# A change to a kernel

A Trainium2 kernel in Tile. Each change is traced through the code before it is run; then its result is given, and at the end why.

## The inputs

From the reference program:

~~~python
D_MODEL = 2048
BATCH = 1
SEQ = 256
DEPTH = 1
MEM_LEN = 256
RMS_EPS = 1e-6
MLSTM_HEADS = 4
MLSTM_WIDTH = D_MODEL // 2
MLSTM_V_DIM = MLSTM_WIDTH // MLSTM_HEADS
MLSTM_QK_DIM = MLSTM_V_DIM // 2
MLSTM_QK_WIDTH = MLSTM_HEADS * MLSTM_QK_DIM
MLSTM_CHUNK = 64
GATE_SOFTCAP = 15.0
RWKV_WIDTH = D_MODEL // 2
RWKV_HEAD = 64
RWKV_HEADS = RWKV_WIDTH // RWKV_HEAD
RWKV_DECAY_RANK = 64
RWKV_A_RANK = 64
RWKV_GATE_RANK = 160
RWKV_GN_EPS = 64e-5
MLSTM_COLS = (MLSTM_QK_WIDTH, MLSTM_QK_WIDTH, MLSTM_WIDTH, MLSTM_WIDTH, MLSTM_HEADS, MLSTM_HEADS)
RWKV_COLS = (RWKV_WIDTH, RWKV_WIDTH, RWKV_WIDTH, RWKV_DECAY_RANK, RWKV_A_RANK, RWKV_GATE_RANK)
MLSTM_TOTAL = sum(MLSTM_COLS)
RWKV_TOTAL = sum(RWKV_COLS)
GATE_TOTAL = 2 * D_MODEL
IN_COLS = MLSTM_TOTAL + RWKV_TOTAL + GATE_TOTAL
XATTN_HEADS = 4
XATTN_HEAD_DIM = 128
XATTN_WIDTH = XATTN_HEADS * XATTN_HEAD_DIM
D_FF = 4 * D_MODEL
CONV_WIDTH = 3
kernel_name = "hybrid_mlstm_rwkv7_gated_xattn_convffn"
~~~

The reference program's inputs, by name, type and shape:

~~~text
x: float32 [1, 256, 2048]
mem: float32 [1, 256, 2048]
mix_pre_norm: float32 [1, 2048]
w_in: float32 [1, 2048, 10536]
mlstm_b_i: float32 [1, 4]
mlstm_b_f: float32 [1, 4]
mlstm_head_norm: float32 [1, 1024]
rwkv_mu: float32 [1, 3360]
rwkv_w0: float32 [1, 1024]
rwkv_w_up: float32 [1, 64, 1024]
rwkv_a0: float32 [1, 1024]
rwkv_a_up: float32 [1, 64, 1024]
rwkv_g_up: float32 [1, 160, 1024]
rwkv_k_k: float32 [1, 1024]
rwkv_k_a: float32 [1, 1024]
rwkv_r_k: float32 [1, 16, 64]
rwkv_ln_g: float32 [1, 1024]
rwkv_ln_b: float32 [1, 1024]
w_branch_a: float32 [1, 1024, 2048]
w_branch_b: float32 [1, 1024, 2048]
w_mix_out: float32 [1, 2048, 2048]
mix_post_norm: float32 [1, 2048]
xattn_pre_norm: float32 [1, 2048]
mem_norm: float32 [1, 2048]
xattn_wq: float32 [1, 2048, 512]
xattn_wkv: float32 [1, 2048, 1024]
xattn_wo: float32 [1, 512, 2048]
xattn_post_norm: float32 [1, 2048]
ffn_pre_norm: float32 [1, 2048]
ffn_w_up: float32 [1, 2048, 16384]
ffn_conv_w: float32 [1, 3, 16384]
ffn_conv_b: float32 [1, 16384]
ffn_w_down: float32 [1, 8192, 2048]
ffn_post_norm: float32 [1, 2048]
~~~

## The kernel

This version passes the check below. Parts that the changes do not touch are left out, as marked.

~~~python
import math
from contextlib import ExitStack
import numpy as np
import concourse.bass as bass
import concourse.tile as tile
from concourse import mybir
F32 = mybir.dt.float32
F32R = mybir.dt.float32r
AF = mybir.ActivationFunctionType
ALU = mybir.AluOpType
AX = mybir.AxisListType
P = 128
D = 2048
S = 256
KD = D // P
EPS = 1e-6
# ... lines 17 to 19 left out
DFF = 8192
# ... lines 21 to 38 left out
class Meter:
    def __init__(self, eng, fixed, per):
        self.eng, self.fixed, self.per, self.spent = eng, fixed, per, 0.0
# ... lines 42 to 52 left out
class Spread:
    RATE_D, RATE_A, CAP = 600.0, 820.0, 1200.0
    def __init__(self, act, dve):
        self.act, self.dve = act, dve
        self.bulk, self.back, self.chains = [], [], []
        self.cd = self.ca = 0.0
        self.tick = 0
    def _piece(self, s):
# ... lines 61 to 63 left out
        except StopIteration:
            s["done"] = True
        self.cd -= self.dve.spent - d0
        self.ca -= self.act.spent - a0
        if s["done"]:
# ... lines 69 to 71 left out
    def add(self, gen, chain=0, phase=0, back=False, ahead_of=None):
        s = {"gen": gen, "done": False, "gap": chain, "next": self.tick + phase}
        if ahead_of in self.back:
            self.back.insert(self.back.index(ahead_of), s)
        else:
            (self.chains if chain else self.back if back else self.bulk).append(s)
        return s
    def half(self):
        self.tick += 1
        self.cd = min(self.cd + self.RATE_D, self.CAP)
        self.ca = min(self.ca + self.RATE_A, self.CAP)
        for s in self.bulk[:1] + self.back[:2]:
            if self.cd > 0 and self.ca > 0 and not s["done"]:
                had = self.cd, self.ca
                self._piece(s)
                if (self.cd, self.ca) != had:
                    break
        for s in list(self.chains):
            if self.tick >= s["next"] and self.cd > -700 and self.ca > -700:
                self._piece(s)
                s["next"] = self.tick + s["gap"]
# ... lines 93 to 95 left out
    def patience(self, s, n):
        for _ in range(n):
            if s["done"]:
                break
            yield
        self.need(s)
    def need(self, s):
        while s and not s["done"]:
            if s in self.bulk:
                self._piece(self.bulk[0])
            elif s in self.back:
                self._piece(self.back[0])
            else:
                self._piece(s)
# ... lines 110 to 113 left out
def _layer(ctx, tc, nc, d, dbg):
    act, dve = Meter(nc.scalar, 200.0, 0.83), Meter(nc.vector, 70.0, 1.04)
    pool, pe, sp = nc.gpsimd, nc.tensor, nc.sync
    side = Spread(act, dve)
    cp = ctx.enter_context(tc.tile_pool(name="cp", bufs=1))
    wp = ctx.enter_context(tc.tile_pool(name="wp", bufs=4))
    mp = ctx.enter_context(tc.tile_pool(name="mp", bufs=1))
    pp = ctx.enter_context(tc.tile_pool(name="pp", bufs=4, space=bass.MemoryType.PSUM))
    def U(name, shape=None, dt=F32):
        return mp.tile(shape or [P, 8, S], dt, tag="U", bufs=7, name=name)
    def T2(name, shape=None, dt=F32):
        return mp.tile(shape or [P, 2, S], dt, tag="T2", bufs=6, name=name)
    def big(name, shape=None, dt=F32):
        return mp.tile(shape or [P, KD, S], dt, tag="big", bufs=2, name=name)
    def hT(name):
        return mp.tile([P, KD, S], F32R, tag="hT", bufs=2, name=name)
    def C(name, tag, shape=None, dt=F32):
        return mp.tile(shape or [P, S], dt, tag=tag, bufs=1, name=name)
    def small(name, shape, bufs=2):
        return mp.tile(shape, F32, tag="sm_" + name, bufs=bufs, name=name)
    def acc(name, shape=None):
        return pp.tile(shape or [P, 512], F32, tag="acc", bufs=4, name=name)
    def aux(name, shape=None):
        return pp.tile(shape or [P, 512], F32, tag="aux", bufs=4, name=name)
    def mm(out, lhsT, rhs, start=True, stop=True):
        pe.matmul(out, lhsT, rhs, start=start, stop=stop, skip_group_check=True)
    def keep_warm(n):
        q = aux("warm", [P, P])
        for _ in range(n):
            mm(q, ones.broadcast_to((P, P)), ones.broadcast_to((P, P)))
    x0 = [U("x0"), U("x1")]
    xq = [x0[c // 4][:, c % 4 * 2:c % 4 * 2 + 2] for c in range(8)]
    par = cp.tile([P, NPAR], F32, name="par")
    act.dma_start(par[:, 0:16], d["par"][:, 0:16])
    act.dma_start(par[:, 16:NPAR], d["par"][:, 16:NPAR])
    con = cp.tile([P, NCON], F32, name="con")
    up = C("up", "bg0", [P, 1024])
    def pcol(n, i=0, w=1):
        return par[:, PC[n] + i:PC[n] + i + w]
    def ccol(n, w, o=0):
        return con[:, CC[n] + o:CC[n] + o + w]
    ident = ccol("id", 128)
    E2 = [slice(0, 64), slice(64, 128)]
# ... lines 157 to 162 stand in the diff
    bf = C("bf", "ysb0", [P, P])
    pool.memset(bf, 0.0)
    for e in range(2):
        pool.memset(bf[E2[e], e * 64:e * 64 + 64], 1.0)
    pool.tensor_copy(bones, bf)
    seg = C("seg", "m1")
    pool.memset(seg, 1.0)
    pool.memset(seg[:, 0:S:64], 0.0)
    om = cp.tile([P, 27], F32, name="om")
    oka = cp.tile([P, 8], F32, name="oka")
    def rstd_of(out, ss, n, eps=EPS):
        v = small("var", [P, 8])[:, 0:out.shape[1]]
        dve.tensor_scalar(v, ss, 1.0 / n, eps, op0=ALU.mult, op1=ALU.add)
        pool.tensor_tensor(out, v, mhalf[:, 0:out.shape[1]], op=ALU.pow)
    def tables(name):
        nc.scalar.preload_act_table_set(name)
        act.spent += 1280.0
    def split(hi, lo, src):
        act.copy(hi, src)
        dve.tensor_sub(lo, src, hi)
    def split_gain(hi, lo, src, g):
        act.activation(hi, src, AF.Identity, scale=g)
        dve.scalar_tensor_tensor(lo, src, g, hi, op0=ALU.mult, op1=ALU.subtract)
    def bc(ap, n):
        return ap.unsqueeze(1).broadcast_to((ap.shape[0], n, ap.shape[1]))
    class Stat:
        def __init__(self, name, tag="ysb1", sq="au"):
            self.name, self.tag, self.sq = name, tag, sq
            self.rc = cp.tile([P, 2], F32, name=name + "_c")
            self.n = 0
            self.done = False
        def start(self):
# ... lines 195 to 223 stand in the diff
            q = aux("stb", [P, S])
            for t in range(2):
                mm(q[:, t * P:(t + 1) * P], self.rc[:, t:t + 1].broadcast_to((P, P)), ident)
            return q
        def column_of_sums(self, n=1):
            self.fold()
            for _ in range(n):
                yield
            self.column()
            self.done = False
            for _ in range(n):
                yield
            self.done = True
        def finish(self, n=2):
            yield from self.column_of_sums(n)
            self.rb = cp.tile([P, S], F32, tag="strb", bufs=1, name=self.name + "_b")
            dve.tensor_copy(self.rb, self.row())
            yield
    blocks = []
    def block(kind, srcs, xs, evac, before=None, cols=512, pool_=None, pre=None, bankwise=False, tail=0):
        blocks.append(dict(kind=kind, srcs=srcs, xs=xs, evac=evac, before=before, cols=cols,
# ... lines 245 to 253 stand in the diff
            while self.nd <= min(upto, len(self.src) - 1):
                s = self.src[self.nd]
                if self.nd < 8:
                    r = self.sm[self.nd // 4][:, self.nd % 4]
                else:
                    r = wp.tile(list(s.shape), F32, tag="raw", bufs=3, name="raw")
                sp.dma_start(r, s)
                self.raw[self.nd] = r
                self.nd += 1
        def staged(self, name, r, i):
            k, c = r.shape[1:]
            up = i - len(self.src) + 384
            o = 0
            if self.kind[i] == "fm":
                o = 16 if i % (16 if up >= 0 else 4) else 24
            w = wp.tile([P, 1024 + 128], F32R, tag=name, bufs=4, name=name)
            return w[:, o:o + k * c].rearrange("p (k c) -> p k c", k=k)
        def hi(self, upto):
            while self.ns <= min(upto, len(self.src) - 1):
                self.dma(self.ns)
                r = self.raw[self.ns]
                wh = self.staged("wh", r, self.ns)
                nc.scalar.copy(wh, r)
                self.st[self.ns] = [wh, None]
                self.ns += 1
        def first(self):
            r, wh, wl = self.raw.pop(0), self.staged("wh", self.src[0], 0), self.staged("wl", self.src[0], 0)
            nc.vector.tensor_copy(wh[:, 0], r[:, 0])
            for kj in range(2):
                x_split(0, kj)
                if kj:
                    nc.scalar.copy(wh[:, 1], r[:, 1])
                nc.vector.tensor_sub(wl[:, kj], r[:, kj], wh[:, kj])
            self.st[0] = [wh, wl]
            self.ns = self.nl = 1
        def lo(self, upto):
            self.hi(upto)
            while self.nl <= min(upto, len(self.src) - 1):
                r = self.raw.pop(self.nl)
                wl = self.staged("wl", r, self.nl)
                nc.vector.tensor_sub(wl, r, self.st[self.nl][0])
                self.st[self.nl][1] = wl
                self.nl += 1
    def tm_products(o, t, c, wx, first, last):
        wh, wl, xh, xl = wx
        t = slice(t // P * P, t // P * P + P)
        c = slice(c, c + 512)
# ... lines 301 to 329 stand in the diff
                side.half()
                side.more = lambda: feed.hi(i + 2)
                ahead = b["xs"](k)
                feed.lo(i + 3)
                feed.dma(i + 6)
                wh, wl = feed.st.pop(i)
                for kj in range(s.shape[1]):
# ... lines 337 to 350 stand in the diff
                                        first, last)
                            if len(banks) == 4 and g == 1:
                                side.half()
                    k += 1
# ... lines 355 to 360 stand in the diff
                for s in tail:
                    w = feed.st.pop(i)
                    for kj in range(s.shape[1]):
# ... lines 364 to 386 stand in the diff
    xs0 = lambda k: (hh[:, k], hl[:, k])
    st0 = Stat("st0")
    def x_split(c, j):
        split_gain(hh[:, c * 2 + j], hl[:, c * 2 + j], xq[c][:, j], pcol("mixg", c * 2 + j))
    def x_piece(c):
        for j in range(2):
            x_split(c, j)
    def x_load(c):
        sp.dma_start(xq[c], d["x"][:, c * 2:c * 2 + 2])
    def pre_sm(ci, feed):
        if ci == 0:
            keep_warm(8)
            feed.first()
            for c in range(1, 3):
                x_piece(c)
                feed.lo(c)
        if ci + 3 < 8:
            x_piece(ci + 3)
        else:
            for c in range((ci - 5) * 2, (ci - 5) * 2 + 2):
                st0.add(xq[c])
        if ci == 4:
            sp.dma_start(con, d["con"])
    def pre_r0(ci, feed):
        if ci == 0:
            sp.dma_start(up[0:64], d["w_up"])
        if ci == 1:
            sp.dma_start(up[64:128], d["a_up"])
    M, tasks = {}, {}
    flip = [0]
    def PR():
        flip[0] += 1
        if flip[0] % 2:
            M["pr"] = C("pr", "bg1", [P, 2, 2, S])
        return M["pr"][:, 1 - flip[0] % 2]
    def shiftmix(out, pr, mi, rows=slice(0, P)):
        act.activation(out[rows], pr[rows], AF.Copy, scale=om[rows, mi:mi + 1])
        dve.scalar_tensor_tensor(out[rows, 1:S], pr[rows, 0:S - 1], pcol("mu", mi)[rows], out[rows, 1:S],
                                 op0=ALU.mult, op1=ALU.add)
    def sm_evac(ps):
        dve.tensor_scalar(om, pcol("mu", 0, 27), -1.0, 1.0, op0=ALU.mult, op1=ALU.add)
        dve.tensor_scalar(oka, pcol("ka", 0, 8), -1.0, 1.0, op0=ALU.mult, op1=ALU.add)
# ... lines 429 to 431 left out
        yield from st0.finish(3)
        pr = PR()
        dve.tensor_mul(pr, ps[0], bc(st0.rb, 2))
        wa, gl = C("wa", "m0"), T2("gl")
        gl0, gl1 = gl[:, 0], gl[:, 1]
        shiftmix(wa, pr[:, 0], 24)
        shiftmix(gl0, pr[:, 1], 25)
        yield
        pr = PR()
        dve.tensor_mul(pr[:, 0], ps[1][:, 0], st0.rb)
        shiftmix(gl1, pr[:, 0], 26, slice(0, 32))
        R = [T2("rows") for _ in range(4)]
        M["rows"] = R
        tasks["gates"] = side.add(gates(), chain=1)
        act.copy(R[0][0:4, 0], pr[32:36, 0])
        act.copy(R[0][0:4, 1], pr[64:68, 0])
# ... lines 448 to 450 left out
    def sm_rest(wa, gl0, gl1):
        hid = [C("xw", "mt1", dt=F32R), C("xa", "mt0", dt=F32R)]
        uh, ul = U("uh", [P, 2, 1024], F32R), C("ul", "au0", [P, 1024], F32R)
        for i, h in enumerate(hid):
            act.copy(h[E2[i]], wa[E2[i]])
            dve.tensor_sub(h[E2[1 - i]], wa[E2[i]], h[E2[i]])
            act.copy(uh[E2[i], i], up[E2[i]])
            yield
            act.copy(uh[E2[1 - i], i], up[E2[i]])
            dve.tensor_sub(ul[E2[i]], up[E2[i]], uh[E2[i], i])
            yield
        for i, (name, bias) in enumerate((("lw", "w0"), ("at", "a0"))):
            o = M[name] = U(name)
            for p4 in range(2):
                qs = [aux("zwa", [P, 2, S]) for _ in range(2)]
                for j in range(4):
                    c = slice((p4 * 4 + j) * P, (p4 * 4 + j + 1) * P)
                    mm(qs[j // 2][:, j % 2], uh[:, i, c], hid[i], start=(j % 2 == 0), stop=False)
                for j in range(4):
                    c = slice((p4 * 4 + j) * P, (p4 * 4 + j + 1) * P)
                    mm(qs[j // 2][:, j % 2], ul[E2[i], c], hid[i][E2[i]], start=False)
                for j in range(4):
                    p = p4 * 4 + j
                    act.activation(o[:, p], qs[j // 2][:, j % 2], AF.Sigmoid, bias=pcol(bias, p))
# ... lines 475 to 480 left out
    cols = cp.tile([P, 8, 4], F32, name="cols")
# ... lines 482 to 485 left out
    def gates():
# ... lines 487 to 505 left out
        src, alt = R4[4], R4[5]
        for s_ in (1, 2, 4, 8, 16, 32):
            dve.tensor_tensor(alt[:, :, s_:64], src[:, :, s_:64], src[:, :, 0:64 - s_], op=ALU.add)
            pool.tensor_copy(alt[:, :, 0:s_], src[:, :, 0:s_])
            src, alt = alt, src
# ... lines 511 to 514 left out
        src, alt = R4[2], R4[3]
        pool.tensor_copy(src, cl4)
        yield
        for s_ in (1, 2, 4, 8, 16, 32):
            dve.tensor_tensor(alt[:, :, s_:64], src[:, :, s_:64], src[:, :, 0:64 - s_], op=ALU.max)
            pool.tensor_copy(alt[:, :, 0:s_], src[:, :, 0:s_])
            src, alt = alt, src
# ... lines 522 to 546 left out
        for _ in range(4):
# ... lines 548 to 560 left out
        for _ in range(4):
# ... lines 562 to 584 left out
    def r_evac(hf):
        def gen(ps):
            if hf == 0:
                M["rr"] = U("rr")
            for g in range(2):
                pr = PR()
# ... lines 591 to 597 left out
    def k_evac(hf):
        def gen(ps):
# ... lines 600 to 603 left out
            for g in range(2):
                pr = PR()
# ... lines 606 to 618 left out
        KR, BK, at, lw, rr = M["KR"], M["BK"], M["at"], M["lw"], M["rr"]
# ... lines 620 to 640 left out
        act.activation(ep, cum, AF.Exp, scale=DECAY)
        yield
        act.activation(nr, nr, AF.Ln)
        act.activation(nr, nr, AF.Exp, scale=-0.5)
# ... lines 645 to 655 left out
        act.activation(nr, cum, AF.Exp, scale=-DECAY)
# ... lines 657 to 669 left out
        for _ in range(3):
# ... lines 671 to 676 left out
    def inverses():
# ... lines 678 to 684 left out
        for hc in range(4):
            hf, c0 = hc // 2, hc % 2 * 2
# ... lines 687 to 722 left out
    def v_evac(hf):
        def gen(ps):
            if hf == 0:
                M["vT"], M["vt"] = U("vT"), U("vt", [P, 2, 1024])
            for g in range(2):
                p0 = hf * 4 + g * 2
                pr = PR()
# ... lines 730 to 755 left out
    def rwkv(hf):
# ... lines 757 to 766 left out
        for c in range(4):
# ... lines 768 to 777 left out
            au = C("au", f"au{hf}", [P, 2, 2, 4, 64])
# ... lines 779 to 859 left out
            sq = bg[:, 0].rearrange("p (a b) -> p a b", a=8)
# ... lines 861 to 924 left out
    def mlstm():
# ... lines 926 to 929 left out
        for t in range(2):
            js = [0] if t == 0 else [0, 1]
# ... lines 932 to 942 left out
            for h2 in range(2):
# ... lines 944 to 950 left out
                ssh = small("ssh", [P, 2])
                jk = T2("jk")
                for j in range(2):
                    h = h2 * 2 + j
                    act.activation(jk[:, j], q[:, j], AF.Square, scale=rd[:, h:h + 1], accum_out=ssh[:, j:j + 1])
                r = small("rh", [P, 2])
                rstd_of(r, ssh, 256)
                dve.tensor_mul(r, r, rd[:, h2 * 2:h2 * 2 + 2])
                for j in range(2):
                    h = h2 * 2 + j
                    o = so[:, t, h * 256:(h + 1) * 256]
                    dve.scalar_tensor_tensor(o, q[:, j], r[:, j:j + 1], o, op0=ALU.mult, op1=ALU.mult)
# ... lines 963 to 965 left out
        for k2 in range(4):
            q = aux("haT", [P, 2, S])
# ... lines 968 to 975 left out
    def hb_split():
        side.need(o1["task"])
        gl0, gl1 = M["gl"]
        gup = [C("gup", f"au{i}", [P, 2, 512]) for i in range(2)]
        for i, w in enumerate(gup):
# ... lines 981 to 984 left out
        gs, g3 = T2("gs", dt=F32R), C("g3", "m0", dt=F32R)
        split(gs[:, 0], gs[:, 1], gl0)
        act.copy(g3[0:32], gl1[0:32])
        dve.tensor_sub(g3[32:64], gl1[0:32], g3[0:32])
        act.copy(g3[64:96], gl1[0:32])
        yield
        yield
        for p2 in range(4):
            if p2 % 2 == 0:
                w = gup[p2 // 2]
                wh, wl = C("gwh", "bg0", [P, 2, 512], F32R), C("gwl", "bg1", [P, 512], F32R)
                split(wh[:, 0], wl, w[:, 0])
                act.copy(wh[0:32, 1], w[0:32, 1])
                dve.tensor_sub(wh[64:96, 1], w[0:32, 1], wh[0:32, 1])
                act.copy(wh[32:64, 1], w[0:32, 1])
                for _ in range(4):
                    yield
            s2 = slice(p2 * 2, p2 * 2 + 2)
            q = aux("zg", [P, 2, S])
            for j in range(2):
                c = slice(p2 % 2 * 256 + j * P, p2 % 2 * 256 + j * P + P)
                mm(q[:, j], wh[:, 0, c], gs[:, 0], stop=False)
                mm(q[:, j], wh[:, 0, c], gs[:, 1], start=False, stop=False)
                mm(q[:, j], wl[:, c], gs[:, 0], start=False, stop=False)
                mm(q[:, j], wh[0:96, 1, c], g3[0:96], start=False)
# ... lines 1010 to 1012 left out
    def gate_evac(i, cb):
        def gen(ps):
            sg = [T2("sg") for _ in range(2)]
            M["sg", i, cb] = sg
            for g in range(2):
                dve.tensor_mul(sg[g], ps[g], bc(st0.rb, 2))
# ... lines 1019 to 1021 left out
    def br_evac(i, cb):
        def gen(ps):
# ... lines 1024 to 1028 left out
            for g in range(2):
                s2 = slice(cb * 4 + g * 2, cb * 4 + g * 2 + 2)
                pa = M["pa"][cb // 2][:, (cb % 2) * 4 + g * 2:(cb % 2) * 4 + g * 2 + 2]
                if i == 0:
                    dve.tensor_mul(pa, ps[g], sg[g])
                else:
                    dve.tensor_mul(sg[g], ps[g], sg[g])
                    dve.tensor_add(sg[g], sg[g], pa)
                    split(M["mg"][0][:, s2], M["mg"][1][:, s2], sg[g])
                yield
        return gen
    def y_evac(b, st, key, gname):
        def gen(ps):
# ... lines 1042 to 1061 stand in the diff
        return v[k2 // 4][:, (k2 % 4) * 2:(k2 % 4) * 2 + 2]
    class Residual:
        def __init__(self, st, key, st2, hi, lo, gname, early):
            self.a = (st, key, hi, lo, gname)
            self.early, self.stats = early, None
            self.st2, self.ready = st2, 0
            self.task = side.add(self.run(), chain=2 if early else 0)
        def run(self):
            st, key, hi, lo, gname = self.a
            z, xr = M[key], M["xr"]
            for _ in range(10):
                if st.done:
                    break
# ... lines 1075 to 1085 stand in the diff
                    act.activation(hi[:, k], part(xr, i)[:, j], AF.Identity, scale=pcol(gname, k))
                for j in js:
                    k = i * 2 + j
                    dve.scalar_tensor_tensor(lo[:, k], part(xr, i)[:, j], pcol(gname, k), hi[:, k],
                                             op0=ALU.mult, op1=ALU.subtract)
# ... lines 1091 to 1098 stand in the diff
            for j in range(2):
                dve.tensor_mul(a[:, j], a[:, j], rb)
            for j in range(2):
                dve.tensor_add(x[:, j], x[:, j], a[:, j])
            scale(1)
            parts(0)
# ... lines 1105 to 1119 stand in the diff
            if self.early:
                self.stats = side.add(self.squares(7), chain=1)
# ... lines 1122 to 1132 stand in the diff
                    break
                yield
# ... lines 1135 to 1141 stand in the diff
    for hf in range(2):
        block("fm", W("w_in", hf), xs0, r_evac(hf), pre=pre_r0 if hf == 0 else None)
    for hf in range(2):
        block("fm", W("w_in", 2 + hf), xs0, k_evac(hf))
    for hf in range(2):
        block("fm", W("w_in", 4 + hf), xs0, v_evac(hf))
    def drain_bulk():
        while side.bulk:
            side._piece(side.bulk[0])
    block("fm", W("w_in", 6), xs0, q_evac(0))
    block("fm", W("w_in", 7), xs0, q_evac(1), )
    for n in range(2):
        block("tm", W("w_in", 8 + n), xs0, vm_evac(n))
    for n in range(2):
        o1 = block("tm", W("w_in", 10 + n), xs0, o_evac(n))
    def need_hb():
        for hf in range(2):
            side.need(tasks[hf])
        side.need(tasks["hb"])
    sty = Stat("sty")
    stm = Stat("stm", "ysb0")
    def mem_prep():
        M["mh"], M["ml"] = hT("mh"), hT("ml")
        ts = []
        for c in range(10):
            if c % 2 == 0 and c < 8:
                ts.append(C("mem", f"bg{c // 2 % 2}", [P, 4, S]))
# ... lines 1169 to 1176 left out
        yield from stm.finish()
    def start_mem():
        tasks["mem"] = side.add(mem_prep(), chain=3)
    def gated(i, cb, before):
        xs = lambda k: (M[("ha", "hb")[i]][0][:, k], M[("ha", "hb")[i]][1][:, k])
        return block("fm", W("w_br", i * 4 + cb), xs, br_evac(i, cb), before=before)
    AHEAD = 2
    for i in range(2):
        for cb in range(4 + AHEAD):
            if cb >= AHEAD:
                before = None
                if cb == AHEAD:
                    before = need_hb if i else lambda: side.need(o1["task"])
                br = gated(i, cb - AHEAD, before)
            if cb < 4:
                block("fm", W("w_in", 12 + i * 4 + cb), xs0, gate_evac(i, cb))
    br["before"] = start_mem
    def load_x():
        M["xr"] = [U("xr0"), U("xr1")]
        for i in range(2):
            sp.dma_start(M["xr"][i], d["x"][:, i * 8:i * 8 + 8])
    def mo_xs(k):
        if k == 12:
            side.need(br["task"])
        return M["mg"][0][:, k], M["mg"][1][:, k]
    for b in range(4):
        block("fm", W("w_mo", b), mo_xs, y_evac(b, sty, "z1", "postg"),
              before=load_x if b == 1 else None)
    stx = Stat("stx")
    mxs = lambda k: (M["mh"][:, k], M["ml"][:, k])
    def start_res1():
# ... lines 1208 to 1225 stand in the diff
        for t in range(2):
            act.activation(M["xv"][t], ps[t], AF.Copy, scale=stm.rc[:, t:t + 1])
        yield
    def stagger(gens):
        live, left = [], list(gens)
        while live or left:
            if left:
                live.append(left.pop(0))
            for g in list(live):
                try:
                    next(g)
                except StopIteration:
# ... lines 1238 to 1258 stand in the diff
        yield
        q = aux("xpT", [P, 2, S])
        for t in range(2):
            for mt in range(2):
                pe.transpose(q[:, mt, t * P:(t + 1) * P], pr[:, t, mt * P:(mt + 1) * P], ident)
# ... lines 1264 to 1270 stand in the diff
        for h2 in range(2):
            q = aux("xo", [P, 2, S])
            for j in range(2):
                h = h2 * 2 + j
                for mt in range(2):
                    mm(q[:, j], M["xv"][mt][:, h * P:(h + 1) * P], M["pT", h][:, mt], start=(mt == 0), stop=(mt == 1))
# ... lines 1277 to 1284 stand in the diff
        side.need(xv["task"])
        side.need(side.add(xo()))
    for b in range(4):
        xo3 = block("fm", W("w_xo", b), lambda k: (M["oT"][:, 0, k], M["oT"][:, 1, k]), y_evac(b, st3, "z2", "xpostg"),
              before=need_o if b == 0 else None, bankwise=b == 3)
    stf = Stat("stf")
    def start_ffn():
        M["cv"] = C("cv", "ysb0", [P, 4, P])
        act.dma_start(M["cv"], d["conv"])
        side.need(xo3["task"])
        M["res"] = Residual(st3, "z2", stf, hT("fh"), hT("fl"), "fg", False)
    M["ac"] = []
    def actile(k):
        while len(M["ac"]) <= (k // 16 if k < 32 else 2 + (k - 32) // 8):
            n = len(M["ac"])
            M["ac"].append(big("ac") if n < 2 else U("ac"))
        return M["ac"][k // 16][:, k % 16] if k < 32 else M["ac"][2 + (k - 32) // 8][:, (k - 32) % 8]
    def fu_evac(b):
        def gen(ps):
            us = [C("us", f"bg{g}", [P, 2, S]) for g in range(2)]
            tt = [[C("tg", f"m{j}") for j in range(2)], [C("tu", f"mt{j}") for j in range(2)]]
            cv = M["cv"]
            def base(i):
                for j in range(2):
                    f = i * 64 + b * 2 + j
                    act.activation(tt[i][j], us[i][:, j], AF.Identity, scale=cv[:, 2, f:f + 1], bias=cv[:, 3, f:f + 1])
            def taps(i):
                for j in range(2):
                    f = i * 64 + b * 2 + j
                    o, u = tt[i][j], us[i][:, j]
                    dve.scalar_tensor_tensor(o[:, 1:S], u[:, 0:S - 1], cv[:, 1, f:f + 1], o[:, 1:S],
                                             op0=ALU.mult, op1=ALU.add)
                    dve.scalar_tensor_tensor(o[:, 2:S], u[:, 0:S - 2], cv[:, 0, f:f + 1], o[:, 2:S],
                                             op0=ALU.mult, op1=ALU.add)
            if b == 0:
                yield from M["res"].wait(30)
                side.add(x_tokens(), chain=8)
            dve.tensor_mul(us[0], ps[0], bc(stf.rb, 2))
            yield
            base(0)
            dve.tensor_mul(us[1], ps[1], bc(stf.rb, 2))
# ... lines 1326 to 1332 left out
            yield
            for j in range(2):
                dve.tensor_mul(actile(b * 2 + j), tt[0][j], tt[1][j])
            yield
        return gen
    def fu_xs(b):
        def xs(k):
            if b == 31 and k == 12:
                asplit(0)
# ... lines 1342 to 1355 stand in the diff
                split(a[:, j], b_[:, j], actile((k + j) % 64))
                M["as"][k + j] = (a[:, j], b_[:, j])
        return M["as"][k]
    def ax(n):
        def xs(k):
            kk = n * 64 + k
            if kk == 58:
                side.need(fu["task"])
            if kk == 24:
# ... lines 1365 to 1369 left out
            return M["as"].pop(kk)
        return xs
    def x_tokens():
        M["xt"] = []
        for f in range(4):
            if f % 2 == 0:
                M["xt"].append(U("xt", [P, 2, 1024]))
            for t in range(2):
                q = aux("xt", [P, 4, P])
                for j in range(4):
                    k = f * 4 + j
                    pe.transpose(q[:, j], M["xr"][k // 8][:, k % 8, t * P:(t + 1) * P], ident)
                act.copy(M["xt"][f // 2][:, t, f % 2 * 512:f % 2 * 512 + 512], q.rearrange("p a b -> p (a b)"))
                yield
# ... lines 1384 to 1391 stand in the diff
                z = mp.tile([P, 2, 1024], F32, tag="hT", bufs=2, name="z3")
# ... lines 1393 to 1398 stand in the diff
            def gain(g):
                c = slice(g % 2 * 512, g % 2 * 512 + 512)
                dve.tensor_mul(z[:, g // 2, c], ps[g], M["gain"][:, n * 1024 + c.start:n * 1024 + c.stop])
            def finish(t):
                ss = small("sso", [P, 1], bufs=2)
                dve.tensor_reduce(ss, ssq[:, t], axis=AX.X, op=ALU.add)
                rstd_of(rco[:, t:t + 1], ss, D)
            def result(t, c):
                f = slice(c % 2 * 512, c % 2 * 512 + 512)
                x, z_ = M["xt"][c // 2][:, t, f], M["z3", c // 2][:, t, f]
                if t and c == 1:
                    act.activation(z_, z_, AF.Copy, scale=rco[:, t:t + 1])
                    pool.tensor_add(x, x, z_)
                else:
                    dve.scalar_tensor_tensor(x, z_, rco[:, t:t + 1], x, op0=ALU.mult, op1=ALU.add)
# ... lines 1414 to 1423 left out
            finish(0)
# ... lines 1425 to 1432 left out
            finish(1)
# ... lines 1434 to 1438 left out
    for n in range(2):
        block("tm", W("w_fd", n), ax(n), fd_evac(n), cols=1024, pool_=acc if n else aux,
              tail=3 if n else 0)
    run()
    drain_bulk()
def _blocks(w, cols):
    k, n = w.shape
    kp = 1024 // cols
    return np.ascontiguousarray(w.reshape(k // (P * kp), kp, P, n // cols, cols).transpose(3, 0, 2, 1, 4))
# ... lines 1448 to 1458 left out
def prepare(i):
# ... lines 1460 to 1462 left out
    feat = lambda v: np.ascontiguousarray(v.reshape(S, KD, P).transpose(2, 1, 0))
# ... lines 1464 to 1504 left out
    fu = f["ffn_w_up"][0].reshape(D, 2, 32, 256).transpose(0, 2, 1, 3).reshape(D, 2 * DFF)
# ... lines 1506 to 1520 left out
~~~

## The check

Each version is built for the chip and then run in the instruction-level simulator with its race detector on. The run must end, and the outputs must be finite and agree with the reference within bounds. A version can fail by a data race, a semaphore race, a deadlock, NaN or inf, wrong values, a read of memory that it has not written, or a refusal by the build. The simulator fills memory that was never written with NaN and refuses most reads of bytes that still belong to an earlier tile. Tile gives a tile its slot at its first write; tiles of one tag take their slots in the order in which the code first writes them, while other ready work may be reordered; a deadlock over slots is found when the kernel is built.

## Change 1, to the kernel above

~~~diff
--- before.py
+++ after.py
@@ -157,6 +157,8 @@
     mhalf = cp.tile([P, 16], F32, name="mhalf")
     pool.memset(mhalf, -0.5)
     act.activation(mhalf[:, 0:1], mhalf[:, 0:1], AF.Copy)
+    epsc = cp.tile([P, 1], F32, name="epsc")
+    pool.memset(epsc, EPS)
     ones = cp.tile([P, 1], F32, name="ones")
     pool.memset(ones, 1.0)
     bones = cp.tile([P, P], F32R, name="bones")
@@ -195,29 +197,34 @@
             self.acc = C(self.name, self.tag, [P, 2, S])
         def square(self):
             return C("sq", f"{self.sq}{self.n % 2}", [P, 2, S])
-        def add(self, src, eng=None):
+        def add(self, src):
             if self.n == 0:
                 self.start()
                 act.activation(self.acc, src, AF.Square)
             else:
                 q = self.square()
                 act.activation(q, src, AF.Square)
-                (eng or dve).tensor_add(self.acc, self.acc, q)
+                dve.tensor_add(self.acc, self.acc, q)
             self.n += 1
         def fold(self):
             dve.tensor_add(self.acc[:, 0], self.acc[:, 0], self.acc[:, 1])
-            self.parts = [self.acc[:, 0]]
-        def last(self, src, tag):
+        def last(self, src, tag, meanwhile):
             self.fold()
-            q = C("sql", tag, [P, 2, S])
-            act.activation(q, src, AF.Square)
-            self.parts += [q[:, 0], q[:, 1]]
+            sq = C("sql", tag, [P, 2, S])
+            for j in range(2):
+                act.activation(sq[:, j], src[:, j], AF.Square)
+            q = aux("stb", [P, S])
+            for i, v in enumerate((self.acc[:, 0], sq[:, 0], sq[:, 1])):
+                mm(q, ones.broadcast_to((P, P)), v, start=(i == 0), stop=(i == 2))
+            meanwhile()
+            self.rb = cp.tile([P, S], F32, tag="strb", bufs=1, name=self.name + "_b")
+            act.activation(self.rb, q, AF.Ln, scale=1.0 / D, bias=epsc)
+            act.activation(self.rb, self.rb, AF.Exp, scale=-0.5)
+            self.done = True
         def column(self):
             q = aux("st", [P, 2])
-            for i, v in enumerate(self.parts):
-                for t in range(2):
-                    mm(q[:, t:t + 1], v[:, t * P:(t + 1) * P], ones, start=(i == 0 and t == 0),
-                       stop=(i == len(self.parts) - 1))
+            for t in range(2):
+                mm(q[:, t:t + 1], self.acc[:, 0, t * P:(t + 1) * P], ones, start=(t == 0))
             rstd_of(self.rc, q, D)
             self.done = True
         def row(self):
@@ -245,9 +252,9 @@
                            pool=pool_ or acc, pre=pre, task=None, bankwise=bankwise, tail=tail))
         return blocks[-1]
     class Feed:
-        def __init__(self):
-            self.src = [s for b in blocks for s in b["srcs"]]
-            self.kind = [b["kind"] for b in blocks for s in b["srcs"]]
+        def __init__(self, order):
+            self.kind = [k for k, s in order]
+            self.src = [s for k, s in order]
             self.raw, self.st, self.nd, self.ns, self.nl = {}, {}, 0, 0, 0
             self.sm = [big(f"wsm{i}", [P, 4, 2, 384]) for i in range(2)]
         def dma(self, upto):
@@ -301,29 +308,49 @@
         mm(o, xh[:, t], wh[:, c], start=first, stop=False)
         mm(o, xl[:, t], wh[:, c], start=False, stop=False)
         mm(o, xh[:, t], wl[:, c], start=False, stop=last)
+    def visits():
+        out = []
+        for b in blocks:
+            n = len(b["srcs"])
+            if b is xv:
+                out.append((b, 0, 3))
+            elif b is xq_:
+                out += [(b, 0, n), (xv, 3, len(xv["srcs"]))]
+            elif b is entry[0]:
+                out += [(v, c, c + 1) for c in range(n) for v in entry]
+            elif b is not entry[1]:
+                out.append((b, 0, n))
+        return out
     def run():
-        feed = Feed()
+        order = visits()
+        feed = Feed([(b["kind"], s) for b, c0, c1 in order for s in b["srcs"][c0:c1]])
         for c in range(8):
             x_load(c)
             feed.dma(c)
         i = 0
-        pend = []
-        for b in blocks:
-            if len(pend) >= 2:
-                side.need(pend[-2])
-            if b["before"]:
-                b["before"]()
-            nm = b["cols"] // P
-            if b["kind"] == "fm":
-                banks = [b["pool"]("fm", [P, 2, S]) for _ in range((nm + 1) // 2)]
-            else:
-                banks = [b["pool"]("tm") for _ in range(2 * (b["cols"] // 512))]
+        pend, ring = [], []
+        for b, c0, c1 in order:
+            if c0 == 0:
+                if len(pend) >= 2 and b["pool"] is acc:
+                    side.need(pend[-2])
+                if b["before"]:
+                    b["before"]()
+                n = (b["cols"] // P + 1) // 2 if b["kind"] == "fm" else 2 * (b["cols"] // 512)
+                b["banks"], b["k"] = [], 0
+                for _ in range(n):
+                    if b["pool"] is acc:
+                        if len(ring) >= 4:
+                            side.need(ring[-4]["task"])
+                        ring.append(b)
+                    b["banks"].append(b["pool"](b["kind"], [P, 2, S] if b["kind"] == "fm" else None))
+            banks, nm, k = b["banks"], b["cols"] // P, b["k"]
             nk = sum(s.shape[1] for s in b["srcs"])
-            k = 0
-            nt = len(b["srcs"]) if b["bankwise"] else b["tail"]
+            srcs, tail = b["srcs"][c0:c1], []
+            end = c1 == len(b["srcs"])
+            nt = (len(srcs) if b["bankwise"] else b["tail"]) if end else 0
             if nt:
-                b["srcs"], tail = b["srcs"][:-nt], b["srcs"][-nt:]
-            for ci, s in enumerate(b["srcs"]):
+                srcs, tail = srcs[:-nt], srcs[-nt:]
+            for ci, s in enumerate(srcs):
                 if b["pre"]:
                     b["pre"](ci, feed)
                 feed.lo(i + 1)
@@ -337,14 +364,19 @@
                     xh, xl = b["xs"](k) if kj else ahead
                     first, last = k == 0, k == nk - 1
                     if b["kind"] == "fm":
+                        steps = []
                         for m in range(nm):
                             o = banks[m // 2][:, m % 2]
                             a, c = wh[:, kj, m * P:(m + 1) * P], wl[:, kj, m * P:(m + 1) * P]
-                            mm(o, a, xh, start=(first and m % 2 == 0), stop=False)
-                            mm(o, a, xl, start=False, stop=False)
-                            mm(o, c, xh, start=False, stop=last)
-                            if nm == 8 and m == 3:
-                                side.half()
+                            steps.append([(o, a, xh, first and m % 2 == 0, False), (o, c, xh, False, last),
+                                          (o, a, xl, False, False)])
+                        if first and entry and b is entry[0]:
+                            steps = [[v[0] for v in steps], [v[1] for v in steps], [v[2] for v in steps]]
+                        else:
+                            steps = [[v[0], v[2], v[1]] for v in steps]
+                        for v in steps:
+                            for w in v:
+                                mm(*w)
                     else:
                         for g, o in enumerate(banks):
                             tm_products(o, g * P * 512 // b["cols"], g * 512 % b["cols"], (wh[:, kj], wl[:, kj], xh, xl),
@@ -355,6 +387,7 @@
                     if kj + 1 < s.shape[1]:
                         side.half()
                 i += 1
+            b["k"] = k
             if nt:
                 feed.lo(i + nt - 1)
                 steps = []
@@ -364,23 +397,32 @@
                         steps.append((w[0][:, kj], w[1][:, kj]) + tuple(b["xs"](k)))
                         k += 1
                     i += 1
+                n = len(steps)
                 for g, o in enumerate(banks):
-                    for si, (wh, wl, xh, xl) in enumerate(steps):
-                        if b["kind"] == "tm":
+                    if b["kind"] == "tm":
+                        for si, (wh, wl, xh, xl) in enumerate(steps):
                             tm_products(o, g * P * 512 // b["cols"], g * 512 % b["cols"], (wh, wl, xh, xl), False,
-                                        si == len(steps) - 1)
-                        for m in range(2 if b["kind"] == "fm" else 0):
+                                        si == n - 1)
+                            if si % 2:
+                                side.half()
+                    else:
+                        turns = [(si, m) for si in range(n) for m in range(2)]
+                        if g + 1 == len(banks):
+                            turns.sort(key=lambda v: v[1])
+                        for ti, (si, m) in enumerate(turns):
+                            wh, wl, xh, xl = steps[si]
                             c = slice((g * 2 + m) * P, (g * 2 + m + 1) * P)
-                            mm(o[:, m], wh[:, c], xh, start=(b["bankwise"] and si == 0 and m == 0), stop=False)
+                            mm(o[:, m], wh[:, c], xh, start=(b["bankwise"] and ti == 0), stop=False)
                             mm(o[:, m], wh[:, c], xl, start=False, stop=False)
-                            mm(o[:, m], wl[:, c], xh, start=False, stop=si == len(steps) - 1)
-                        if si % 2:
-                            side.half()
+                            mm(o[:, m], wl[:, c], xh, start=False, stop=si == n - 1)
+                            if ti % 4 == 3:
+                                side.half()
                     if g == 0:
                         feed.lo(i + 1)
                 feed.dma(i + 4)
-            b["task"] = side.add(b["evac"](banks))
-            pend.append(b["task"])
+            if end:
+                b["task"] = side.add(b["evac"](banks))
+                pend.append(b["task"])
     def W(name, blk):
         return [d[name][blk, c] for c in range(d[name].shape[1])]
     hh, hl = hT("hh"), hT("hl")
@@ -1042,20 +1084,23 @@
             if b == 0:
                 M[key] = [U("z0"), U("z1")]
             z = M[key][b // 2]
-            late = b == 3 and key == "z2"
-            if late:
-                st.add(ps[0])
-                st.last(ps[1], "bg0")
-                st.column()
-            for g in range(2):
-                if not late:
-                    st.add(ps[g])
-                for j in range(2):
+            def carry(g, js=(0, 1)):
+                for j in js:
                     m = (b % 2) * 4 + g * 2 + j
                     act.activation(z[:, m], ps[g][:, j], AF.Copy, scale=pcol(gname, b * 4 + g * 2 + j))
-                if g or not late:
-                    yield
-            if b == 3 and not late:
+            if b == 3 and key == "z2":
+                st.add(ps[0])
+                carry(0)
+                st.last(ps[1], "bg0", lambda: carry(1, (0,)))
+                yield
+                carry(1, (1,))
+                yield
+                return
+            for g in range(2):
+                st.add(ps[g])
+                carry(g)
+                yield
+            if b == 3:
                 yield from st.column_of_sums()
         return gen
     def part(v, k2):
@@ -1075,11 +1120,11 @@
                 yield
             while not st.done:
                 side._piece(side.bulk[0])
-            if not self.early:
-                keep_warm(2)
-            rb = st.row()
-            if not self.early:
-                keep_warm(4)
+            if self.early:
+                rb = st.row()
+            else:
+                rb = st.rb
+                keep_warm(5)
             def parts(i, js=(0, 1)):
                 for j in js:
                     k = i * 2 + j
@@ -1091,8 +1136,8 @@
                 self.ready = i + 1
             def scale(i):
                 dve.tensor_mul(part(z, i), part(z, i), bc(rb, 2))
-            def add(i, eng):
-                eng.tensor_add(part(xr, i), part(xr, i), part(z, i))
+            def add(i):
+                dve.tensor_add(part(xr, i), part(xr, i), part(z, i))
             if self.early:
                 yield
             a, x = part(z, 0), part(xr, 0)
@@ -1105,15 +1150,15 @@
             yield
             for i in range(1, 8):
                 if i == 1:
-                    add(1, dve)
+                    add(1)
                 if i < 7:
                     scale(i + 1)
-                    add(i + 1, pool)
+                    add(i + 1)
                 parts(i)
                 if i == 1 and not self.early:
                     side.more()
                 if self.early:
-                    self.st2.add(part(xr, i - 1), pool)
+                    self.st2.add(part(xr, i - 1))
                 elif i == 6:
                     self.stats = side.add(self.squares(0), chain=1)
                 yield
@@ -1122,11 +1167,14 @@
                 yield
         def squares(self, i0):
             for i in range(i0, 8):
-                self.st2.add(part(M["xr"], i), pool)
+                self.st2.add(part(M["xr"], i))
                 yield
             for _ in range(2):
                 yield
-            yield from self.st2.finish(2)
+            if self.early:
+                yield from self.st2.column_of_sums(2)
+            else:
+                yield from self.st2.finish(2)
         def wait(self, n):
             for _ in range(n):
                 if self.stats and self.stats["done"]:
@@ -1135,7 +1183,7 @@
             side.need(self.task)
             side.need(self.stats)
         def tile(self, k):
-            n = min(k // 2 + 3, 8)
+            n = min(k // 2 + (3 if self.early else 2), 8)
             side.until(self.task, lambda: self.ready >= n)
             return self.a[2][:, k], self.a[3][:, k]
     block("fm", [d["w_sm"][c] for c in range(8)], xs0, sm_evac, cols=384, pre=pre_sm)
@@ -1208,18 +1256,18 @@
         side.need(tasks["mem"])
         M["qh"] = big("qh", dt=F32R), big("ql", dt=F32R)
         M["res"] = Residual(sty, "z1", stx, M["qh"][0], M["qh"][1], "xg", True)
+        tables("natural_log_exp_and_others")
     def kx_evac(ps):
         M["kT"] = [T2("kT") for _ in range(2)]
         for g in range(2):
             dve.tensor_mul(M["kT"][g], ps[g], bc(stm.rb, 2))
         yield
     def qx_evac(ps):
-        yield from M["res"].wait(8)
         M["qT"] = [T2("qT") for _ in range(2)]
         for g in range(2):
-            dve.tensor_mul(M["qT"][g], ps[g], bc(stx.rb, 2))
-            yield
+            act.copy(M["qT"][g], ps[g])
         tasks["sm"] = side.add(stagger([softmax(h) for h in range(4)]), chain=1)
+        yield
     def vx_evac(ps):
         xv = C("xv", "bg0", [P, 2, 512])
         M["xv"] = [xv[:, t] for t in range(2)]
@@ -1238,21 +1286,25 @@
                     live.remove(g)
             yield
     def softmax(h):
-        sc = 128 ** -0.5
         qT, kT = M["qT"], M["kT"]
         q = aux("xsc", [P, 2, S])
         for t in range(2):
             mm(q[:, t], qT[h // 2][:, h % 2, t * P:(t + 1) * P], kT[h // 2][:, h % 2])
         mx = small("mx", [P, 2])
         dve.tensor_reduce(mx, q, axis=AX.X, op=ALU.max)
-        dve.tensor_scalar(mx, mx, -sc, None, op0=ALU.mult)
-        yield
-        if h == 0:
+        yield
+        yield from M["res"].wait(4)
+        if "sx" not in M:
             M["spr"] = C("spr", "bg1", [P, 2, 2, S])
+            M["sx"] = small("sx", [P, 2, 2], bufs=1)
+            for i, sc in enumerate((128 ** -0.5, -128 ** -0.5)):
+                dve.tensor_scalar(M["sx"][:, i], stx.rc, sc, None, op0=ALU.mult)
+        sx = M["sx"]
+        dve.tensor_mul(mx, mx, sx[:, 1])
         pr = M["spr"][:, h % 2]
         ps_ = small("psum", [P, 2])
         for t in range(2):
-            act.activation(pr[:, t], q[:, t], AF.Exp, scale=sc, bias=mx[:, t:t + 1], accum_out=ps_[:, t:t + 1])
+            act.activation(pr[:, t], q[:, t], AF.Exp, scale=sx[:, 0, t:t + 1], bias=mx[:, t:t + 1], accum_out=ps_[:, t:t + 1])
         dve.reciprocal(ps_, ps_)
         for t in range(2):
             dve.tensor_scalar(pr[:, t], pr[:, t], ps_[:, t:t + 1], None, op0=ALU.mult)
@@ -1264,7 +1316,7 @@
         if h % 2 == 0:
             M["pTs", h // 2] = C("pT", f"au{h // 2}", [P, 2, 2, S])
         M["pT", h] = M["pTs", h // 2][:, h % 2]
-        dve.tensor_copy(M["pT", h], q)
+        act.copy(M["pT", h], q)
         yield
     def xo():
         M["oT"] = U("oT", [P, 2, 4, S], F32R)
@@ -1277,8 +1329,8 @@
             split(M["oT"][:, 0, h2 * 2:h2 * 2 + 2], M["oT"][:, 1, h2 * 2:h2 * 2 + 2], q)
             yield
     block("fm", W("w_xk", 0), mxs, kx_evac, before=start_res1)
-    block("fm", W("w_xq", 0), lambda k: M["res"].tile(k), qx_evac)
-    xv = block("tm", W("w_xv", 0), mxs, vx_evac)
+    xv = block("tm", W("w_xv", 0), mxs, vx_evac, tail=2)
+    xq_ = block("fm", W("w_xq", 0), lambda k: M["res"].tile(k), qx_evac)
     st3 = Stat("st3")
     def need_o():
         side.need(tasks["sm"])
@@ -1342,14 +1394,17 @@
                 asplit(2)
             return M["res"].tile(k)
         return xs
+    entry = []
     for b in range(32):
         fu = block("fm", W("w_fu", b), fu_xs(b), fu_evac(b),
               before=start_ffn if b == 0 else None, pool_=aux if b == 2 else acc)
+        if b < 2:
+            entry.append(fu)
     M["as"] = {}
     def asplit(k):
         if k not in M["as"]:
             n = k // 2
-            a = mp.tile([P, 1024 + 128], F32R, tag=f"au{n % 2}", bufs=1, name="as")[:, 112:112 + 1024]
+            a = mp.tile([P, 1024 + 128], F32R, tag=f"au{n % 2}", bufs=1, name="as")[:, 0:1024]
             a = a.rearrange("p (i j s) -> p i j s", i=2, j=2)
             a, b_ = a[:, 0], a[:, 1]
             for j in range(2):
@@ -1384,8 +1439,6 @@
     def load_gain():
         M["gain"] = mp.tile([P, D], F32, tag="hT", bufs=2, name="gain")
         sp.dma_start(M["gain"], d["fpg"].partition_broadcast(P))
-    ssq = small("ssq", [P, 2, 4], bufs=1)
-    rco = small("rco", [P, 2], bufs=1)
     def fd_evac(n):
         def gen(ps):
             if n:
@@ -1393,6 +1446,9 @@
             else:
                 z = U("z3", [P, 2, 1024])
             M["z3", n] = z
+            if n == 0:
+                M["ssq"], M["rco"] = small("ssq", [P, 2, 4], bufs=1), small("rco", [P, 2], bufs=1)
+            ssq, rco = M["ssq"], M["rco"]
             def squares(g):
                 jk = T2("jk", [P, 512])
                 act.activation(jk, ps[g], AF.Square, accum_out=ssq[:, g // 2, n * 2 + g % 2:n * 2 + g % 2 + 1])
~~~

### Trace

1. Hunks in order.
- `epsc` [P,1] is new, memset by `pool`.
- `Stat.add` loses its engine. `fold` drops `parts`. `last` now squares, sums by matmul into one `aux` bank, and writes `rb` (tag `strb`) by Ln and Exp. `column` reads `acc[:, 0]` only.
- `Feed` takes an order. `visits` splits `xv` at chunk 3 around `xq_`, and interleaves the first two `w_fu` blocks.
- `run` gains `ring` for the four `acc` slots, stores `banks` and `k` per block, reorders fm products, and alters the tail loops.
- `y_evac` gains `carry`. `Residual` uses `st.rb` when late, moves pool adds to DVE, and ends early statistics with `column_of_sums(2)`. `tile` asks one step less when late.
- `start_res1` preloads a table set. `qx_evac` loses its wait and scale. `softmax` waits itself, after taking its `aux` tile, and scales by `sx` from `stx.rc`.
- `asplit` starts at column 0. `ssq` and `rco` are made in `fd_evac(0)`.

2. `last`: are the operands legal and written? `ones.broadcast_to((P, P))` is the stationary form `keep_warm` uses. The three moving operands are fp32 [P,256] in SBUF, and 256 columns fit one bank. `start=(i == 0)` clears the bank and the other two add. `epsc` is written by `pool.memset(epsc, EPS)`. Exp(-0.5·Ln(ss/D+eps)) is the reciprocal root. Closed by those lines.

3. Bank bits in the sorted tail of the last xo bank. Turns run m=0 for all si, then m=1, with start only at `ti == 0`. The Trainium skill's PSUM page says `first_mm` clears the whole bank's bits, so the first m=1 matmul overwrites. The `entry[0]` reorder likewise starts at m=0 before m=1 in each bank. Values hold.

4. Order and slots of `acc`. `kx` takes two, `xv` two; for `xq_`, `ring[-4]` is `kx`, whose task exists and is forced. For xo block 0, `pend[-2]` is `xq_`, so `tasks["sm"]` exists before `need_o`. For fu1, `ring[-4]` is xo3, already needed by `start_ffn`. fu2 sits in `aux` and stays out of the ring. `xv` resumes at k=6 from `b["k"]`, and start is true only at k=0. No `acc` cycle appears.

5. Softmax values. q is unnormalised, and its partition is the query token. `stx.rc[:, t]` is the token's rstd, so Exp(q·rc·sc − max·rc·sc) is right. `sx[:, 0, t:t+1]` is [P,1] fp32. The arithmetic is sound.

6. Can the four `aux` slots fill before `stx.rc` exists? `softmax` takes `q = aux("xsc", ...)`, reduces it, yields, then does `yield from M["res"].wait(4)`. The last read of q is the Exp, which needs `sx`, hence `stx.rc`, hence `column`, which takes `aux("st", [P, 2])`. `stagger` starts one head per pass: pass 1 h0, pass 2 h1, pass 3 h2, pass 4 h3. h0's four wait yields fall in passes 2 to 5, and it forces the statistics only in pass 6. So by pass 4 all four `aux` slots hold `xsc`. If `column` is traced after that, its tile is fifth and needs a slot that only an Exp depending on it can free. The question is which is traced first.

7. Pieces remaining for the statistics. The task's closing piece does `self.stats = side.add(self.squares(7), chain=1)`. Then come piece 1 (add, yield), 2 and 3 (yields), 4 (`fold`, yield), 5 (yield), 6 (`column`). If the add happens at half h, `column` falls at h+6 at the earliest. If `qx_evac` runs at half X, h3 takes its slot at X+3. Safety needs h+6 ≤ X+3; on a tie statistics come earlier in `chains`.

8. Count DVE budget: 600 per half, cap 1200, chain gate -700, bulk gate 0. Costs from `Meter(nc.vector, 70.0, 1.04)`: 602 for 512 columns, 336 for 256. A middle residual piece is scale 602, add 602, two `lo` 672, square add 602: 2478, the last two sums now on DVE. The first piece is about 2618, i=1 is 1876, i=7 is 1274.
- `kx` has 8 chunks of two k, two halves each: 16 halves; `xv` 0..2 gives 6; `xq_` starts at half 23.
- The `mo3` evacuation, limited by ScalarE budget, sets `sty.done` near half 6. The residual (gap 2) takes its row at 7 and its first piece at 9: cd 1200 falls to -1418.
- i=1 at half 11 (-218 to -2094), i=2 at 14 (to -2772), i=3 at 18 (to -2850), i=4 at 22 (to -2928). Ready is 5.
- `kx_evac` never saw cd above 0, so the ring forces it: about -4130.

9. Through `xq_`, with `tile` asking k//2+3. k=0, 2, 4 ask 3, 4, 5: met. i=5 runs at half 28 (-532 to -3010). At k=8 (half 31, -1210) ready 7 forces i=6: -3688. At k=10 (half 33, -2488) ready 8 forces i=7: about -3760. The gate reopens above -700 at half 39, already in `xv` chunk 3; there the closing piece adds the statistics. At half 40 cd is about +440, so bulk runs `qx_evac`, which adds `sm` with gap 1. So h=39, X=40: `column` at 45 or later, h3's `xsc` at 43 or soon after. 45 ≤ 43 fails.

10. Does the gate separate them? At 40: piece 1 costs 602, pass 1's reduce about 72, leaving about -235. At 41 to 43 both advance each half (cd stays above the chain gate of -700), so the fourth `xsc` is taken with statistics at piece 4. If budgets were worse, `need_o` would do `side.need(tasks["sm"])` and push passes alone, reaching the same order through h0's `side.need(self.stats)`. A deficit smaller than about 2100 at k=10 would escape; the count gives 3760. The bodies of `_piece` and `until` are partly left out; the printed deductions `self.cd -= self.dve.spent - d0` support the count.

11. Remaining places. `asplit`'s 0:1024 lies inside its 1152 columns. `M["ssq"]` is made by evacuation 0, ahead of 1 in bulk. `strb` passes from st3 to stf after all scales are issued. Late `tile` asks k//2+2, and k//2+1 suffices. All close.

12. Weighing: values and operands look right. The fault is the slot cycle: four `xsc` tiles hold `aux` until Exp, Exp needs `stx.rc`, and `column` needs a fifth slot. The build should find it as a deadlock. The remaining doubt is the cost estimate that orders the two tasks.

Verdict before the run: it deadlocks (chance of passing: 29 in 100).

### Result

The version deadlocked.

~~~text
DeadlockException: Deadlock detected!
Tile raw_9510 (needed by I-9511, InstDMACopy from kernel.py::267) is waiting for a slot of tag 'raw' (without tag= or offset=, a tile's tag is its name) of pool 'wp' (bufs=3); all of that tag's slots are held by raw_9422, raw_9452, raw_9482.
Tile mx_9504 (needed by I-9505, InstTensorReduce from kernel.py::51) is waiting for a slot of tag 'sm_mx' of pool 'mp' (bufs=2); all of that tag's slots are held by mx_9476, mx_9493.
If the tiles on a line above must be live at the same time, raise bufs= for their tag or give some of them another tag.
  line 1573, in kernel: with tile.TileContext(nc) as tc:
~~~

## Trying a fix

Step 6 found that heads pile up before `stx.rc`, but the message names `sm_mx` (`bufs=2`), not `aux`: mx_9504 waits behind mx_9476 and mx_9493, likely heads 0, 1 and 2. Each `mx` stays held until its Exp reads it as bias, and the change made that Exp need `sx`, hence `stx.rc`. `stagger` adds a head per pass; with `wait(4)` head 0 forces the statistics in pass 6, while head 2 writes the third `mx` in pass 3. The DVE work behind that reduce, the statistics and weight splits included, likely stalls, so raw_9510 finds its three slots full. A repair must trace the statistics before head 2 starts. More `mx` slots alone would leave the `aux` cycle; `wait(1)` closes both and keeps two heads' early products.

~~~diff
--- before.py
+++ after.py
@@ -1294,5 +1294,5 @@
         dve.tensor_reduce(mx, q, axis=AX.X, op=ALU.max)
         yield
-        yield from M["res"].wait(4)
+        yield from M["res"].wait(1)
         if "sx" not in M:
             M["spr"] = C("spr", "bg1", [P, 2, 2, S])
~~~

Head 0 reduces in pass 1, yields once in pass 2 and forces the statistics in pass 3, before `stagger` steps head 2. By then two `mx` slots and two `aux` banks are held, so `column` has a bank, and head 0's Exp is traced before the third `mx`. No space is added. The doubt is the left-out lines of `_piece` and `until` under this earlier force, and a later fault in the new xo or w_fu order. Chance of passing: 77 in 100.

The patched version passed the check.

The pass confirms that tracing the statistics, and with them head 0's scaling of `mx` and its Exp, before head 2's `mx` ends the deadlock, and that nothing behind it stops the check. The patch cures the cycle; only heads 2 and 3 lose their place before the statistics. "A repair must trace the statistics before head 2 starts" and "More `mx` slots alone would leave the `aux` cycle" are too strong: neither was run apart. The stalled DVE work and the weight-split link stay inferences.

## Why change 1 failed

The rule, from the code and the message: a slot must not be needed ahead of the work that frees it when that work can itself be held up by the need. `bufs=2` for `mx` also stood before the change. There `qx_evac` ran `yield from M["res"].wait(8)` before any head started, and each head's Exp followed one pass after its `mx`, so no third `mx` waited on unfinished statistics.

On a chip. The build stops while the instructions are being ordered, so no program exists and nothing reaches a chip.

The trace in hindsight. The outcome was reached by a wrong cause: the trace blamed `aux`; the message names `sm_mx` and `raw`. Step 6 came nearest, seeing heads take slots before `stx.rc` exists, but it never counted `mx`.

Step 7, "Safety needs h+6 ≤ X+3": false; the third `mx` is wanted in pass 3, half X+2. Head 0 leaves its wait early only when the statistics task is done, in its eighth piece at h+8, so step 10's escape at a deficit under about 2100 falls with it.

Step 8, "i=1 is 1876": false; three 602 operations plus 672 give 2478, so half 11 ends at -2696, and i=2 and i=3 each fall one half later. The forced `kx_evac` then comes before i=4, which by the same count falls at half 25, not 22; the closing piece moves to half 40 and `qx_evac` to 41, so their order stands.

Step 12, "four `xsc` tiles hold `aux`": false as the reported cause; two `mx` tiles hold `sm_mx`.

Step 10 rested on left-out `_piece` and `until`. The runs settle that the statistics came too late; an `aux` shortage stays unconfirmed, since the patched version has them traced by pass 3, with at most two `xsc` tiles taken before.

To carry over. When a wait moves into staggered generators, count every tag taken before it, small ones included, against `bufs` for all generators that can start before the awaited work is traced.
